# A change to a kernel

A Trainium2 kernel in raw Bass. Each change is traced through the code before it is run; then its result is given, and at the end why.

## The inputs

From the reference program:

~~~python
D_MODEL = 2048
BATCH = 1
SEQ = 256
DEPTH = 2
MIX = D_MODEL
D_MLA = MIX // 2
D_CONV = MIX - D_MLA
N_HEADS = 8
NOPE_DIM = 128
ROPE_DIM = 64
V_DIM = D_MLA // N_HEADS
QK_DIM = NOPE_DIM + ROPE_DIM
Q_LORA = 512
KV_LORA = 256
ROPE_THETA = 10000.0
Q_BLOCK = 128
CONV_K = 31
IN_COLS = Q_LORA + KV_LORA + ROPE_DIM + D_MLA + 2 * D_CONV + D_CONV
EPS = 1e-6
DEPTH_2 = 1
GRID_W = 64
D_MIX = D_MODEL
NH_A = 4
DH_A = D_MIX // 2 // NH_A
W_A = NH_A * DH_A
NH_B = 8
DH_B = (D_MIX - W_A) // NH_B
W_B = NH_B * DH_B
CHUNK = 64
WIN_ROWS_MAX = 8
WIN_COLS = 16
D_FF = ((8 * D_MODEL // 3 + 255) // 256) * 256
CONV_W = 3
N_MOD = 6
N_GATES = 4 * NH_A
IN_SIZES = (W_A, W_A, W_A, W_A, N_GATES, W_B, W_B, W_B)
IN_COLS_2 = sum(IN_SIZES)
IN_SPLITS = tuple(int(s) for s in np.cumsum(IN_SIZES)[:-1])
_drawn_inputs = setup_inputs
def setup_inputs(seed=0):
    out = dict(first_inputs(seed))
    for name, value in second_inputs(seed + 1).items():
        if name != "x":
            out[name + "_2"] = value
    return out
def setup_inputs(seed=0):
    import zlib
    import numpy as np
    out = dict(_drawn_inputs(seed))
    spreads = {}
    factors = {'ada_b': 2.794,
     'q_lat_g': 8.0,
     'kv_lat_g': 3.987,
     'q_norm_g': 8.0,
     'k_norm_g': 8.0,
     'glu_b': 8.0,
     'dw_b': 5.653,
     'conv_ln_g': 3.042,
     'conv_ln_b': 8.0,
     'b_pw': 5.612,
     'g_norm1_2': 8.0,
     'g_head_a_2': 45.2,
     'rpb_2': 8.0,
     'g_norm2_2': 8.0,
     'conv_b_2': 23.698,
     'g_final_2': 8.595}
    for name, (base, spread) in spreads.items():
        noise = np.random.default_rng([zlib.crc32(name.encode()), seed]).standard_normal(out[name].shape)
        drawn = base * np.exp(spread * noise) if base else spread * noise
        out[name] = __import__('jax').numpy.asarray(drawn.astype(out[name].dtype))
    for name, factor in factors.items():
        out[name] = (out[name] * factor).astype(out[name].dtype)
    return out
~~~

## The kernel

This version passes the check below. Parts that the changes do not touch are left out, as marked.

~~~python
from contextlib import ExitStack
import math
import concourse.bass as bass
from concourse import mybir
F32 = mybir.dt.float32
F32R = mybir.dt.float32r
I32 = mybir.dt.int32
ALU = mybir.AluOpType
ACT = mybir.ActivationFunctionType
AX_X = mybir.AxisListType.X
P = 128
T = 256
TT = T // P
DM = 2048
KT = DM // P
LAYERS = 2
NH = 8
NOPE, ROPE, QLORA, KVLORA = 128, 64, 512, 256
QK = NOPE + ROPE
HALF = ROPE // 2
DC = 1024
CT = DC // P
TAPS = 31
NHA, DHA = 4, 256
DFF = 5632
FT = DFF // P
GRID = 64
ROWS = T // GRID
WIN_ROWS, WIN_COLS = 8, 16
EPS = 1e-6
FAR = -1e30
CB = 256
UK = 8
UNIT = UK * CB
RAW, PARTS = 4, 2
GROUP = 2048
PAD = 2 * GRID - 1
ROPE_THETA = 10000.0
ROUND = 1.5 * 2.0 ** 23
PI_IN = 3.1415925
TWO_PI = (6.28125, 1.93500518798828125e-3, 3.01991598195675e-7)
class Product:
    def __init__(self, name, weights, blocks, cols, units, body, kind, hi, lo, col, ada=None):
        self.name, self.weights, self.blocks, self.cols = name, weights, blocks, cols
        self.units, self.body, self.kind, self.hi, self.lo = units, body, kind, hi, lo
        self.col, self.ada = col, ada
        self.u0 = self.b0 = 0
    def unit(self, i, k, u):
        per = self.body * len(self.units)
        fixed = self.u0 + k * len(self.units) + u
        return i * per + fixed, fixed
def program(nc, a, out):
    ctx = ExitStack()
    base = -(-nc.sbuf_base // 32) * 32
    with ctx:
        def at(name, kb, shape, dt=F32):
            return nc.alloc_sbuf_tensor_at(name, shape, dt, offset=base + int(kb * 1024))
        def sem(name):
            return ctx.enter_context(nc.semaphore(name))
        def bank(name):
            return ctx.enter_context(nc.psum_tensor(name, [P, 512], F32))
# ... lines 62 to 65 left out
        h_hi = at("h_hi", 80, [P, KT, T], F32R)
        h_lo = at("h_lo", 96, [P, KT, T], F32R)
        un_hi = at("un_hi", 80, [P, CT, T], F32R)
        un_lo = at("un_lo", 88, [P, CT, T], F32R)
# ... lines 70 to 86 left out
        pos_i = at("pos_i", 118 + 704 / 1024, [P, TT], I32)
        pos_f = at("pos_f", 118 + 736 / 1024, [P, TT])
        W0 = 118.75
        ada_raw = at("ada_raw", W0, [P, 2, GROUP])
        ada_acc = at("ada_acc", W0 + 16, [P, GROUP])
        causal = at("causal", W0 + 24, [P, TT, T])
        g_qk = at("g_qk", W0 + 26, [P, LAYERS, 2, QK])
# ... lines 94 to 102 left out
        UW = TAPS - 1 + T
# ... lines 104 to 155 left out
        G_hi = at("G_hi", W0, [P, FT, T], F32R)
        G_lo = at("G_lo", W0 + 44, [P, FT, T], F32R)
# ... lines 158 to 164 left out
        rpb_pad = nc.dram_tensor("rpb_pad", [NH * (2 * WIN_ROWS - 1), PAD], F32).ap()
        w_loaded = [sem(f"w_loaded{s}") for s in range(RAW)]
        g_free = [sem("g_free0"), sem("g_free1")]
        ada_loaded = [sem("ada_loaded0"), sem("ada_loaded1")]
        w_hi_done = sem("w_hi_done")
        w_split = sem("w_split")
        w_used = sem("w_used")
        ada_used = sem("ada_used")
        const_loaded = sem("const_loaded")
        x_loaded = sem("x_loaded")
        c_loaded = sem("c_loaded")
        ident_zero = sem("ident_zero")
# ... lines 177 to 179 left out
        silu_done = sem("silu_done")
# ... lines 181 to 235 left out
        gate_bias_loaded = sem("gate_bias_loaded")
        sel_done = sem("sel_done")
        glu_tap = sem("glu_tap")
        full = [(0, UK), (UK, UK)]
        prods = []
        def product(*args, **kw):
            g = Product(*args, **kw)
            if prods:
                g.u0 = prods[-1].u0 + prods[-1].blocks * len(prods[-1].units)
                g.b0 = prods[-1].b0 + prods[-1].blocks
            prods.append(g)
            return g
        def plain(start):
            return lambda i, k, B: start + (i * B + k) * CB
        O_ROPE, O_GATE = QLORA + KVLORA, QLORA + KVLORA + ROPE
        O_U, O_CG = O_GATE + DC, O_GATE + 3 * DC
        G = {}
        for l in range(LAYERS):
            wi = a["w_in"][l]
            G["lat", l] = product("lat", wi, 3, CB, full, 3, "a", h_hi, h_lo, plain(0))
            G["krope", l] = product("krope", wi, 1, ROPE, full, 1, "b", h_hi, h_lo, plain(O_ROPE))
            G["u", l] = product("u", wi, 8, CB, full, 2, "a", h_hi, h_lo,
                                lambda i, k, B: O_U + i * CB + (1 - k) * DC, ada=(2 + 3 * l, 0, 2))
            G["gate", l] = product("gate", wi, 4, CB, full, 2, "a", h_hi, h_lo, plain(O_GATE),
                                   ada=(3 + 3 * l, 0, 2))
            G["cgate", l] = product("cgate", wi, 4, CB, full, 2, "a", h_hi, h_lo, plain(O_CG),
                                    ada=(3 + 3 * l, 8, 2))
            G["pw", l] = product("pw", a["w_pw"][l], 4, CB, [(0, 8)], 4, "a", un_hi, un_lo, plain(0))
            G["q", l] = product("q", a["w_q_up"][l], 4, 2 * QK, [(0, 4)], 4, "b",
                                lat_hi[:, 0:4, :], lat_lo[:, 0:4, :],
                                lambda i, k, B: (i * B + k) * 2 * QK)
            G["kv", l] = product("kv", a["w_kv_up"][l], 8, CB, [(0, 2)], 4, "b",
                                 lat_hi[:, 4:6, :], lat_lo[:, 4:6, :], plain(0))
            G["out", l] = product("out", a["w_out"][l], 8, CB, full, 2, "a", h_hi, h_lo, plain(0),
                                  ada=(4 + 3 * l, 0, 2))
        w2 = a["w_in_2"][0]
        O_KA, O_VA, O_OA, O_G = DC, 2 * DC, 3 * DC, 4 * DC
        O_QB = O_G + 4 * NHA
        G["qb"] = product("qb", w2, 4, CB, full, 2, "a", h_hi, h_lo, plain(O_QB), ada=(8, 0, 2))
        G["kb"] = product("kb", w2, 4, CB, full, 2, "a", h_hi, h_lo, plain(O_QB + DC), ada=(8, 8, 2))
        G["vb"] = product("vb", w2, 4, CB, full, 2, "b", h_hi, h_lo, plain(O_QB + 2 * DC))
        G["qa"] = product("qa", w2, 4, CB, full, 2, "a", h_hi, h_lo, plain(0), ada=(9, 0, 2))
        G["ka"] = product("ka", w2, 4, CB, full, 2, "a", h_hi, h_lo, plain(O_KA), ada=(9, 8, 2))
        G["va"] = product("va", w2, 4, CB, full, 2, "b", h_hi, h_lo, plain(O_VA), ada=(10, 0, 2))
        G["oa"] = product("oa", w2, 4, CB, full, 2, "a", h_hi, h_lo, plain(O_OA), ada=(10, 8, 2))
        G["mg"] = product("mg", w2, 1, 4 * NHA, full, 1, "b", h_hi, h_lo, plain(O_G))
        G["out2"] = product("out2", a["w_out_2"][0], 8, CB, full, 2, "a", h_hi, h_lo, plain(0),
                            ada=(11, 0, 2))
        G["up"] = product("up", a["w_up_2"][0], 2 * FT // 2, CB, full, 2, "a", h_hi, h_lo,
                          lambda i, k, B: i * CB + (1 - k) * DFF)
        G["down"] = product("down", a["w_down_2"][0], 8, CB,
                            [(k, min(UK, FT - k)) for k in range(0, FT, UK)], 2, "a", G_hi, G_lo,
                            plain(0))
        after = {id(g): n for g, n in zip(prods, prods[1:] + [None])}
        PA, PB, PC = 236, 348, 476
# ... lines 291 to 303 left out
        USE = {n: i for i, n in enumerate(uses)}
        def stat_write(pe, use):
            if USE[use]:
                pe.wait_ge(stat_read, USE[use])
        def stat_wait(e, use):
            e.wait_ge(stat_ready, USE[use] + 1)
        X_TR, PAR_TR, QK_TR, Y_TR = 0, 8, [11, 27], 43
# ... lines 311 to 315 left out
        par_sources.append([a["g_head_a_2"][0], a["g_norm2_2"][0], a["g_final_2"], a["conv_b_2"][0], a["conv_w_2"][0, 0]])
        par_sources.append([a["conv_w_2"][0, 1], a["conv_w_2"][0, 2]])
        n_const = sum(len(v) for v in par_sources) + 3 * LAYERS + 2
        def bodies(e, g, step):
            n = g.blocks // g.body
            if n > 1:
                with e.Fori(0, n) as i:
                    for k in range(g.body):
                        step(i, k)
            else:
                for k in range(g.body):
                    step(0, k)
        def ahead(e, g, prep, finish):
            n = g.blocks // g.body
            follower = after[id(g)]
            def one(i, k, last):
                if k + 1 < g.body:
                    prep(g, i, k + 1)
                elif not last:
                    prep(g, i + 1, 0)
                elif follower is not None and len(follower.units) <= PARTS:
                    prep(follower, 0, 0)
                finish(i, k)
                if last and follower is not None and len(follower.units) > PARTS:
                    prep(follower, 0, 0)
            if n > 1:
                with e.Fori(0, n - 1) as i:
                    for k in range(g.body):
                        one(i, k, False)
            for k in range(g.body):
                one(n - 1, k, k == g.body - 1)
        def wait_loaded(e, g, i, k, u):
            per, fixed = g.body * len(g.units), g.unit(0, k, u)[1]
            e.wait_ge(w_loaded[fixed % RAW], i * (16 * per // RAW) + 16 * (fixed // RAW + 1))
        def wait_full(e, g, i, k):
            e.wait_ge(w_used, g.unit(i, k, len(g.units) - 1)[0] + 1)
        def wait_out(e, g):
            for p in range(2):
                e.wait_ge(g_free[p], 2 * ((g.b0 + g.blocks + 1 - p) // 2))
        def half(g, k, q):
            cols = T if g.kind == "a" else g.cols
            return banks_g[(g.b0 + k) % 2][q][:, 0:cols]
        def freed(ins, g, k):
            ins.then_inc(g_free[(g.b0 + k) % 2], 1)
        def wait_read(e, g, i, k, q):
            e.wait_ge(g_free[(g.b0 + k) % 2], i * g.body + (2 * ((g.b0 + k) // 2) + q + 1))
        def tile_of(t, i, k, q, B, first=0):
            return t[:, bass.ds(i * (2 * B) + (2 * k + q + first), 1), :].rearrange("p a b -> p (a b)")
        def col_of(t, i, k, q, B, first):
            return t[:, bass.ds(i * (2 * B) + (2 * k + q + first), 1)]
        def ada_parts(g, i, k):
            if g.ada is not None:
                n, m0, per = g.ada
                for s in range(per):
                    fixed = m0 + per * k + s
                    yield n, i * (per * g.body) + fixed, i * (per * g.body // 2), fixed
        block = ctx.enter_context(nc.Block())
        @block.sync
        def _(sp):
            def ada_load(n, m, slot):
                w, grp, _ = groups[n]
                src = w.rearrange("(p m) n -> p m n", m=KT)[:, bass.ds(m, 1), grp * GROUP:(grp + 1) * GROUP]
                sp.dma_start(ada_raw[:, slot:slot + 1, :], src).then_inc(ada_loaded[slot], 16)
            def load(g, i, k):
                for u, (k0, nk) in enumerate(g.units):
                    n, fixed = g.unit(i, k, u)
                    if fixed >= RAW:
                        sp.wait_ge(w_split, n - RAW + 1)
                    src = g.weights.rearrange("(k p) n -> p k n", p=P)[
                        :, k0:k0 + nk, bass.ds(g.col(i, k, g.body), g.cols)]
                    dst = w_raw[:, fixed % RAW, 0:nk * g.cols].rearrange("p (k n) -> p k n", k=nk)
                    sp.dma_start(dst, src).then_inc(w_loaded[fixed % RAW], 16)
                for n, m, _, fixed in ada_parts(g, i, k):
                    sp.wait_ge(ada_used, m + 17 * n)
                    ada_load(n, m, fixed % 2)
            for n in range(2):
                for m in range(KT):
                    if n or m >= 2:
                        sp.wait_ge(ada_used, 17 * n + m)
                    ada_load(n, m, m % 2)
            for g in prods:
                if g is G["up"]:
                    load(g, 0, 0)
                    n = g.blocks // g.body
                    with sp.Fori(0, n - 1) as i:
                        load(g, i, 1)
                        load(g, i + 1, 0)
                    load(g, n - 1, 1)
                else:
                    bodies(sp, g, lambda i, k: load(g, i, k))
            for b in range(8):
                sp.wait_ge(tr_read, Y_TR + b + 1)
                t, c = b // 4, b % 4
                sp.dma_start(out[0, t * P:(t + 1) * P, c * 512:(c + 1) * 512],
                             y_tok[:, t, c * 512:(c + 1) * 512]).then_inc(stored, 16)
            sp.wait_ge(stored, 16 * 8)
        @block.gpsimd
        def _(pool):
            steps = [0]
            def link(ins):
                steps[0] += 1
                ins.then_inc(pool_step, 1)
                pool.wait_ge(pool_step, steps[0])
            pool.memset(ident[:], 0.0).then_inc(ident_zero, 1)
            pool.wait_ge(ident_zero, 1)
            pool.affine_select(out=ident[:], in_=ident[:], compare_op=ALU.not_equal, fill=1.0, base=0,
                               pattern=[[-1, P]], channel_multiplier=1).then_inc(ident_done, 1)
            pool.memset(eps_t[:], EPS)
            pool.memset(ones[:], 1.0).then_inc(ones_done, 1)
            link(pool.memset(causal[:], 0.0))
            for t in range(TT):
                ins = pool.affine_select(out=causal[:, t, :], in_=causal[:, t, :], compare_op=ALU.is_ge,
                                         fill=FAR, base=P * t, pattern=[[-1, T]], channel_multiplier=1)
            ins.then_inc(mask_done, 1)
            wait_out(pool, G["out", LAYERS - 1])
            link(pool.memset(lower[:], 0.0))
            for t in range(TT):
                ins = pool.affine_select(out=lower[:, t, :], in_=lower[:, t, :], compare_op=ALU.is_ge,
                                         fill=FAR, base=-P * t, pattern=[[1, T]], channel_multiplier=-1)
            ins.then_inc(mask_done, 1)
            nrow = NH * (2 * WIN_ROWS - 1)
            link(pool.memset(zrow[:], 0.0))
            pool.dma_start(rpb_pad, zrow[0:nrow, 0:PAD]).then_inc(pad_stored, 16)
            pool.wait_ge(pad_stored, 16)
            mid = GRID - WIN_COLS
            pool.dma_start(rpb_pad[:, mid:mid + 2 * WIN_COLS - 1],
                           a["rpb_2"][0].rearrange("h r c -> (h r) c")).then_inc(pad_stored, 16)
            pool.wait_ge(pad_stored, 32)
            for r in range(ROWS):
                g0 = GRID * (r % 2)
                for h in range(NH):
                    src = bass.AP(rpb_pad.tensor, (h * (2 * WIN_ROWS - 1) + WIN_ROWS - 1 - r) * PAD,
                                  [[1, GRID], [PAD, ROWS], [1, GRID]])
                    pool.dma_start(bias[g0:g0 + GRID, r // 2, h], src).then_inc(bias_loaded, 16)
            pool.wait_ge(bias_loaded, 16 * ROWS * NH)
            every = bias[:].rearrange("p t h r c -> p (t h r) c")
            nv, near, outer = 2 * NH * ROWS, WIN_COLS // 2, GRID - WIN_COLS
            for g0 in range(0, P, GRID):
                left = every[g0:g0 + GRID, :, 0:outer]
                link(pool.affine_select(out=left, in_=left, compare_op=ALU.is_ge, fill=FAR,
                                        base=near - (GRID - 1), pattern=[[0, nv], [1, outer]],
                                        channel_multiplier=1))
                right = every[g0:g0 + GRID, :, WIN_COLS:GRID]
                ins = pool.affine_select(out=right, in_=right, compare_op=ALU.is_ge, fill=FAR,
                                        base=(GRID - 1) + near - 1 - WIN_COLS,
                                        pattern=[[0, nv], [-1, outer]], channel_multiplier=-1)
                ins.then_inc(bias_masked, 1)
            wait_out(pool, G["mg"])
            link(pool.memset(sel[:], 0.0))
            link(pool.affine_select(out=sel[:], in_=sel[:], compare_op=ALU.not_equal, fill=1.0, base=0,
                                    pattern=[[-1, NHA], [0, P]], channel_multiplier=1))
            pool.dma_start(g_bias[:], a["b_gates_2"][0].rearrange("(k r) -> r k", r=NHA),
                           allow_slow_non_contiguous=True).then_inc(gate_bias_loaded, 16)
            pool.memset(one_row[:], 1.0).then_inc(sel_done, 1)
        @block.scalar
        def _(act):
            steps = [0]
            def link(ins):
                steps[0] += 1
                ins.then_inc(act_step, 1)
                act.wait_ge(act_step, steps[0])
# ... lines 477 to 494 left out
            def tr_copy(n, dst):
                act.wait_ge(tr_ready, n + 1)
                sz = 1
                for d in dst.shape[1:]:
                    sz *= d
                src = ring3[n % 3][0:dst.shape[0], 0:sz]
                if len(dst.shape) == 3:
                    src = src.rearrange("p (a b) -> p a b", b=dst.shape[2])
                act.activation(dst, src, ACT.Copy).then_inc(tr_read, 1)
            for b in range(8):
                tr_copy(X_TR + b, xT[:, 2 * b:2 * b + 2, :])
# ... lines 506 to 508 left out
            act.wait_ge(rope_reduced, 1)
            act.activation(sinT[:], wrap[:, 0], ACT.Sin)
            act.activation(cosT[:], wrap[:, 1], ACT.Sin).then_inc(rope_done, 1)
            def prep(g, i, k):
                for u, (k0, nk) in enumerate(g.units):
                    n, fixed = g.unit(i, k, u)
                    if fixed >= PARTS:
                        act.wait_ge(w_used, n - PARTS + 1)
                    wait_loaded(act, g, i, k, u)
                    sz = nk * g.cols
                    act.activation(w_hi[:, fixed % PARTS, 0:sz], w_raw[:, fixed % RAW, 0:sz],
                                   ACT.Copy).then_inc(w_hi_done, 1)
            def none(i, k):
                pass
            def halves(g, dst, func, bias_of=None, view=lambda x: x):
                def finish(i, k):
                    wait_full(act, g, i, k)
                    for q in range(2):
                        kw = {} if bias_of is None else {"bias": bias_of(i, k, q)}
                        freed(act.activation(dst(i, k, q), view(half(g, k, q)), func, **kw), g, k)
                ahead(act, g, prep, finish)
            def norm(r, buf, shift):
                if r == 0:
                    act.wait_ge(tr_read, X_TR + 8)
                else:
                    wait_out(act, [G["out", 0], G["out", 1], G["out2"], G["down"]][r - 1])
                for j in range(4):
                    act.activation(buf[:, 4 * j:4 * j + 4, :], xT[:, 4 * j:4 * j + 4, :],
                                   ACT.Square).then_inc(sq_ready, 1)
                stat_wait(act, f"norm{r}")
                act.activation(rstd[:, 0, :], stat[:, 0:T], ACT.Sqrt, scale=1.0 / DM,
                               bias=eps_t[:]).then_inc(stat_read, 1)
                if shift is not None:
                    for t in range(KT):
                        act.wait_ge(t_ready, KT * r + t + 1)
                        act.activation(h_hi[:, t, :], buf[:, t, :], ACT.Identity,
                                       bias=mod[:, shift, t:t + 1]).then_inc(h_hi_ready, 1)
            def attention(at_, lg, pt):
                def exps(n):
                    act.wait_ge(max_ready, n + 1)
                    s = n % 2
                    for t in range(TT):
                        ins = act.activation(lg[:, s, t, :], lg[:, s, t, :], ACT.Exp, bias=negmax[:, s, t:t + 1],
                                             accum_out=sums[:, s, t:t + 1])
                    ins.then_inc(exp_ready, 1)
                exps(NH * at_)
                for h in range(NH):
# ... lines 556 to 559 left out
                    act.activation(pt[:, n % 2], bankT[:].rearrange("p (t q) -> p t q", t=TT),
                                   ACT.Copy).then_inc(pt_out, 1)
            def split_mix(n, src):
                for j in range(4):
                    act.activation(h_hi[:, 4 * j:4 * j + 4, :], src[:, 4 * j:4 * j + 4, :],
                                   ACT.Copy).then_inc(mix_hi_done, 1)
            prep(prods[0], 0, 0)
            for l in range(LAYERS):
# ... lines 568 to 573 left out
                def gate_of_u(i, k, g=g, l=l, p0=p0):
                    if k == 1:
                        return
                    wait_full(act, g, i, k)
                    wait_read(act, g, i - 1, 1, 1)
                    for q in range(2):
                        ins = act.activation(sig[:, q, :], half(g, k, q), ACT.Sigmoid,
                                             bias=par[:, bass.ds(i * 2 + p0 + 78 + q, 1)])
                        freed(ins, g, k)
# ... lines 583 to 602 left out
                link(ins)
                act.activation(un_hi[:], conv[:], ACT.Copy).then_inc(un_hi_done, 1)
                ahead(act, G["pw", l], prep, none)
                halves(G["q", l], lambda i, k, q: q_tok[:, q, 2 * k:2 * k + 2, :], ACT.Copy,
                       view=lambda x: x.rearrange("p (h d) -> p h d", h=2))
                g = G["kv", l]
                def kv_out(i, k, g=g):
                    wait_full(act, g, i, k)
                    for q in range(2):
                        src = half(g, k, q)
                        act.activation(k_tok[:, q, bass.ds(i * g.body + k, 1), 0:NOPE].rearrange("p a b -> p (a b)"),
                                       src[:, 0:NOPE], ACT.Copy)
                        freed(act.activation(v_tok[:, q, bass.ds(i * (g.body * P) + k * P, P)],
                                             src[:, NOPE:2 * NOPE], ACT.Copy), g, k)
# ... lines 617 to 625 left out
                act.wait_ge(o_read, NH * (l + 1))
                wait_out(act, G["pw", l])
                split_mix(l, mixsrc)
                ahead(act, G["out", l], prep, none)
            norm(2, scr2, 6)
            flip = lambda x: x.rearrange("p (r c) -> p r c", c=GRID)
            halves(G["qb"], lambda i, k, q: flip(tile_of(qbT, i, k, q, 2))[:, :, ::-1], ACT.Copy, view=flip)
            halves(G["kb"], lambda i, k, q: tile_of(kbT, i, k, q, 2), ACT.Copy)
# ... lines 634 to 636 left out
            halves(G["qa"], lambda i, k, q: tile_of(qaT, i, k, q, 2), ACT.Copy)
            halves(G["ka"], lambda i, k, q: tile_of(kaT, i, k, q, 2), ACT.Copy)
            halves(G["va"], lambda i, k, q: va_tok[:, q, bass.ds(i * (2 * CB) + k * CB, CB)], ACT.Copy)
            halves(G["oa"], lambda i, k, q: tile_of(oaT, i, k, q, 2), ACT.Sigmoid)
# ... lines 641 to 673 left out
            def glu_act(i, k, g=g):
                for q in range(2):
                    if k == 0:
                        wait_read(act, g, i, 0, q)
                        act.activation(glu[:, q, :], glu[:, q, :], ACT.Gelu,
                                       bias=par[:, bass.ds(i * 2 + PB + 40 + q, 1)]).then_inc(glu_out, 1)
                    else:
                        wait_read(act, g, i, 1, q)
                        act.activation(tile_of(G_hi, i, 0, q, 1), glu[:, q, :], ACT.Copy).then_inc(G_hi_done, 1)
            ahead(act, g, prep, glu_act)
            ahead(act, G["down"], prep, none)
# ... lines 685 to 688 left out
        def _(dve):
            steps = [0]
            def link(ins):
                steps[0] += 1
                ins.then_inc(dve_step, 1)
                dve.wait_ge(dve_step, steps[0])
            def ada_zero(n):
                ada_zeroed = dve.memset(ada_acc[:], 0.0)
                ada_zeroed.then_inc(ada_used, 1)
            def ada_add(n, m, slot, load_count):
                dve.wait_ge(ada_loaded[slot], load_count)
                dve.wait_ge(ada_used, m + 17 * n + 1)
                dve.scalar_tensor_tensor(out=ada_acc[:], in0=ada_raw[:, slot, :],
                                         scalar=c_act[:, 0 if n < 6 else 1, bass.ds(m, 1)],
                                         in1=ada_acc[:], op0=ALU.mult, op1=ALU.add).then_inc(ada_used, 1)
            def mod_out(n):
                stat_wait(dve, f"mod{n}")
                b = groups[n][2]
                ins = dve.tensor_tensor(mod[:, n, :], stat[:, 0:KT], par[:, b:b + KT], ALU.add)
                ins.then_inc(stat_read, 1)
                dve.wait_ge(stat_read, USE[f"mod{n}"] + 1)
            def ada_start(n):
                ada_zero(n)
                for m in range(KT):
                    ada_add(n, m, m % 2, 16 * ((KT * n + m) // 2 + 1))
            def prep(g, i, k):
                for u, (k0, nk) in enumerate(g.units):
                    n, fixed = g.unit(i, k, u)
                    dve.wait_ge(w_hi_done, n + 1)
                    sz = nk * g.cols
                    dve.tensor_tensor(w_lo[:, fixed % PARTS, 0:sz], w_raw[:, fixed % RAW, 0:sz],
                                      w_hi[:, fixed % PARTS, 0:sz].bitcast(F32), ALU.subtract).then_inc(w_split, 1)
            def through(g, finish=None):
                def both(i, k):
                    for n, m, half_i, fixed in ada_parts(g, i, k):
                        ada_add(n, m, fixed % 2, half_i * 16 + 16 * ((KT * n + fixed) // 2 + 1))
                    if finish is not None:
                        finish(i, k)
                if g.ada is not None and g.ada[1] == 0:
                    ada_zero(g.ada[0])
                ahead(dve, g, prep, both)
            def norm(r, buf, gain, scale, shift):
                if scale is not None:
                    link(dve.scalar_tensor_tensor(out=gainA[:], in0=mod[:, scale, :], scalar=1.0,
                                                  in1=par[:, gain:gain + KT], op0=ALU.add, op1=ALU.mult))
                    per_tile = gainA[:]
                else:
                    per_tile = par[:, gain:gain + KT]
                dve.wait_ge(stat_read, USE[f"norm{r}"] + 1)
                link(dve.reciprocal(rstd[:, 0, :], rstd[:, 0, :]))
                for t in range(KT):
                    ins = dve.scalar_tensor_tensor(out=buf[:, t, :], in0=xT[:, t, :], scalar=per_tile[:, t:t + 1],
                                                   in1=rstd[:, 0, :], op0=ALU.mult, op1=ALU.mult)
                    ins.then_inc(t_ready, 1)
                if shift is not None:
                    for t in range(KT):
                        dve.wait_ge(h_hi_ready, KT * r + t + 1)
                        dve.scalar_tensor_tensor(out=h_lo[:, t, :], in0=buf[:, t, :], scalar=mod[:, shift, t:t + 1],
                                                 in1=h_hi[:, t, :].bitcast(F32), op0=ALU.add,
                                                 op1=ALU.subtract).then_inc(h_ready, 1)
            def attention(at_, lg, scale, mask_of, finish):
                def soft(h):
                    n = NH * at_ + h
                    dve.wait_ge(scores_ready, n + 1)
                    s = n % 2
                    link(dve.scalar_tensor_tensor(out=lg[:, s], in0=bankS[:].rearrange("p (t k) -> p t k", t=TT),
                                                  scalar=scale, in1=mask_of(h), op0=ALU.mult, op1=ALU.add))
                    link(dve.reduce_max(negmax[:, s, :], lg[:, s], AX_X))
                    dve.tensor_scalar(negmax[:, s, :], negmax[:, s, :], -1.0, None, ALU.mult).then_inc(max_ready, 1)
                def normalise(h):
                    n = NH * at_ + h
                    dve.wait_ge(exp_ready, n + 1)
                    s = n % 2
                    link(dve.reciprocal(rsums[:, s, :], sums[:, s, :]))
                    for t in range(TT):
                        ins = dve.tensor_scalar(lg[:, s, t, :], lg[:, s, t, :], rsums[:, s, t:t + 1], None, ALU.mult)
                    ins.then_inc(p_ready, 1)
                def output(h):
                    dve.wait_ge(o_ready, NH * at_ + h + 1)
                    finish(h).then_inc(o_read, 1)
                soft(0)
                for h in range(NH):
# ... lines 771 to 775 left out
                output(NH - 1)
            def split_mix(n, src):
                for j in range(4):
                    dve.wait_ge(mix_hi_done, 4 * n + j + 1)
                    dve.tensor_tensor(h_lo[:, 4 * j:4 * j + 4, :], src[:, 4 * j:4 * j + 4, :],
                                      h_hi[:, 4 * j:4 * j + 4, :].bitcast(F32), ALU.subtract).then_inc(mix_ready, 1)
            def residual(g, n):
                def finish(i, k):
                    wait_full(dve, g, i, k)
                    for q in range(2):
                        x = tile_of(xT, i, k, q, 2)
                        ins = dve.scalar_tensor_tensor(out=x, in0=half(g, k, q), scalar=col_of(mod[:, n, :], i, k, q, 2, 0),
                                                       in1=x, op0=ALU.mult, op1=ALU.add)
                        freed(ins, g, k)
                return finish
# ... lines 791 to 805 left out
            link(dve.tensor_tensor(turns, turns, cosT[:], ALU.add))
            dve.tensor_scalar(turns, turns, PI_IN, -PI_IN, ALU.min, ALU.max).then_inc(rope_reduced, 1)
            dve.wait_ge(tr_read, PAR_TR + 3)
            mod_out(0)
# ... lines 810 to 819 left out
                def value_of_u(i, k, g=g, l=l, p0=p0):
                    if k == 0:
                        return
                    wait_full(dve, g, i, k)
                    wait_read(dve, g, i, 0, 1)
                    for q in range(2):
                        dst = u_pad[:, bass.ds(i * 2 + q, 1), TAPS - 1:UW].rearrange("p a b -> p (a b)")
                        ins = dve.scalar_tensor_tensor(out=dst, in0=half(g, k, q),
                                                       scalar=par[:, bass.ds(i * 2 + p0 + 70 + q, 1)],
                                                       in1=sig[:, q, :], op0=ALU.add, op1=ALU.mult)
                        freed(ins, g, k)
# ... lines 831 to 872 left out
                def pw_out(i, k, g=g, p0=p0):
                    wait_full(dve, g, i, k)
                    for q in range(2):
                        c = 2 * k + q
                        freed(dve.scalar_tensor_tensor(out=cgate[:, c, :], in0=half(g, k, q),
                                                       scalar=par[:, p0 + 110 + c:p0 + 111 + c], in1=cgate[:, c, :],
                                                       op0=ALU.add, op1=ALU.mult), g, k)
# ... lines 880 to 944 left out
            for h in range(NHA):
# ... lines 946 to 955 left out
                for d in range(2):
# ... lines 957 to 967 left out
                    dve.wait_ge(num_read, n + 1)
                dve.tensor_tensor(hA[:, 2 * h:2 * h + 2, :], hA[:, 2 * h:2 * h + 2, :], htmp[:], ALU.add).then_inc(hA_done, 1)
                dve.wait_ge(hA_done, h + 1)
            dve.wait_ge(stat_read, USE[f"hA{NHA - 1}"] + 1)
# ... lines 972 to 982 left out
            def glu_dve(i, k, g=g):
                wait_full(dve, g, i, k)
                for q in range(2):
                    if k == 0:
                        src, acc = half(g, k, q), glu[:, q, :]
                        w = [par[:, bass.ds(i * 2 + first + q, 1)] for first in (PB + 84, PC, PC + FT)]
                        dve.tensor_scalar(acc, src, w[1], None, ALU.mult).then_inc(glu_tap, 1)
                        dve.wait_ge(glu_tap, i * 4 + 2 * q + 1)
                        dve.scalar_tensor_tensor(out=acc[:, 1:T], in0=src[:, 0:T - 1], scalar=w[0], in1=acc[:, 1:T],
                                                 op0=ALU.mult, op1=ALU.add).then_inc(glu_tap, 1)
                        dve.wait_ge(glu_tap, i * 4 + 2 * q + 2)
                        ins = dve.scalar_tensor_tensor(out=acc[:, 0:T - 1], in0=src[:, 1:T], scalar=w[2],
# ... lines 995 to 1000 left out
                if k == 1:
                    for q in range(2):
                        dve.wait_ge(G_hi_done, i * 2 + q + 1)
                        dve.tensor_tensor(tile_of(G_lo, i, 0, q, 1), glu[:, q, :],
                                          tile_of(G_hi, i, 0, q, 1).bitcast(F32), ALU.subtract).then_inc(G_ready, 1)
                    dve.wait_ge(G_ready, i * 2 + 2)
            through(g, glu_dve)
# ... lines 1008 to 1010 left out
        def _(pe):
            def multiply(g, ready=None):
                def step(i, k):
                    b = g.b0 + k
                    if b >= 2:
                        pe.wait_ge(g_free[b % 2], i * g.body + 2 * (b // 2))
                    for u, (k0, nk) in enumerate(g.units):
                        n, fixed = g.unit(i, k, u)
# ... lines 1019 to 1035 left out
            def summed(use, tiles, cols=T):
                stat_write(pe, use)
                for n, x in enumerate(tiles):
                    last = pe.matmul(stat[:, 0:cols], ones[:], x, start=(n == 0), stop=(n == len(tiles) - 1))
                last.then_inc(stat_ready, 1)
            def reduce_mod(n):
                pe.wait_ge(ada_used, 17 * (n + 1))
                stat_write(pe, f"mod{n}")
                for t in range(KT):
                    last = pe.matmul(stat[:, t:t + 1], ada_acc[:, t * P:(t + 1) * P], ones[:, 0:1], start=True, stop=True)
                last.then_inc(stat_ready, 1)
            def norm(r, buf):
                stat_write(pe, f"norm{r}")
                for t in range(KT):
                    if t % 4 == 0:
                        pe.wait_ge(sq_ready, 4 * r + t // 4 + 1)
                    last = pe.matmul(stat[:, 0:T], ones[:], buf[:, t, :], start=(t == 0), stop=(t == KT - 1))
                last.then_inc(stat_ready, 1)
            def tr_bank(n):
                if n >= 3:
                    pe.wait_ge(tr_read, n - 2)
                return ring3[n % 3]
            def attention(at_, scores, v_of, lg, pt):
                def score(h):
                    if h:
                        pe.wait_ge(max_ready, NH * at_ + h)
                    scores(h).then_inc(scores_ready, 1)
# ... lines 1063 to 1141 left out
                def scores(h):
                    for t in range(TT):
                        o = bankS[:, t * T:(t + 1) * T]
                        pe.matmul(o, qnT[:, h, t * P:(t + 1) * P], knT[:, h, :], start=True, stop=False)
                        last = pe.matmul(o, qrT[:, h, t * P:(t + 1) * P], krT[:, h, :],
                                         start=False, stop=True)
                    return last
# ... lines 1149 to 1159 left out
            def scores2(h):
                for t in range(TT):
                    last = pe.matmul(bankS[:, t * T:(t + 1) * T], qbT[:, h, t * P:(t + 1) * P], kbT[:, h, :],
                                     start=True, stop=True)
                return last
# ... lines 1165 to 1235 left out
_INS = ["x", "c", "positions", "ada_w", "ada_b", "norm_g", "w_in", "q_lat_g", "w_q_up", "kv_lat_g", "w_kv_up",
# ... lines 1237 to 1239 left out
def kernel(**inputs):
# ... lines 1241 to 1246 left out
    a = {n[3:]: nc.dram_tensor(n, v.shape, mybir.dt.from_np(v.dtype), kind="ExternalInput").ap()
         for n, v in arrays.items()}
    out = nc.dram_tensor("out_0", (1, T, DM), F32, kind="ExternalOutput").ap()
# ... lines 1250 to 1253 left out
~~~

## The check

Each version is built for the chip and then run in the instruction-level simulator with its race detector on. The run must end, and the outputs must be finite and agree with the reference within bounds. A version can fail by a data race, a semaphore race, a deadlock, NaN or inf, wrong values, a read of memory that it has not written, or a refusal by the build. The simulator fills memory that was never written with NaN and refuses most reads of bytes that still belong to an earlier tile. The race detector takes semaphore waits and drains, with what follows from them, as order. Queue order serves between TensorE's matmuls and transposes, except in the row-tile case below; on another engine it does not order a compute instruction's write after an earlier compute instruction's read, whatever the distance. It also counts as data races, when nothing orders them, two engines on one PSUM bank and 32-partition quadrant, reads included; two matmuls from different row tiles of one tiling mode into one bank and quadrant; and two Pool instructions in which different Q7 cores both read or both write the same 16 partitions, the cores being counted from each operand's start partition. A wait on an engine's compute instruction covers its earlier compute instructions. Most reads of SBUF or PSUM bytes last written under another tensor's name are refused, padding included.

## Change 1, to the kernel above

~~~diff
--- before.py
+++ after.py
@@ -30,10 +30,13 @@
 EPS = 1e-6
 FAR = -1e30
 CB = 256
-UK = 8
+UK = 4
 UNIT = UK * CB
-RAW, PARTS = 4, 2
+RAW, PARTS = 8, 4
 GROUP = 2048
+AC = 1024
+AU = KT * GROUP // AC
+ASLOTS = 4
 PAD = 2 * GRID - 1
 ROPE_THETA = 10000.0
 ROUND = 1.5 * 2.0 ** 23
@@ -87,7 +90,7 @@
         pos_i = at("pos_i", 118 + 704 / 1024, [P, TT], I32)
         pos_f = at("pos_f", 118 + 736 / 1024, [P, TT])
         W0 = 118.75
-        ada_raw = at("ada_raw", W0, [P, 2, GROUP])
+        ada_raw = at("ada_raw", W0, [P, ASLOTS, AC])
         ada_acc = at("ada_acc", W0 + 16, [P, GROUP])
         causal = at("causal", W0 + 24, [P, TT, T])
         g_qk = at("g_qk", W0 + 26, [P, LAYERS, 2, QK])
@@ -165,11 +168,12 @@
         rpb_pad = nc.dram_tensor("rpb_pad", [NH * (2 * WIN_ROWS - 1), PAD], F32).ap()
         w_loaded = [sem(f"w_loaded{s}") for s in range(RAW)]
         g_free = [sem("g_free0"), sem("g_free1")]
-        ada_loaded = [sem("ada_loaded0"), sem("ada_loaded1")]
+        ada_loaded = [sem(f"ada_loaded{s}") for s in range(ASLOTS)]
         w_hi_done = sem("w_hi_done")
         w_split = sem("w_split")
         w_used = sem("w_used")
         ada_used = sem("ada_used")
+        ada_zeroed = sem("ada_zeroed")
         const_loaded = sem("const_loaded")
         x_loaded = sem("x_loaded")
         c_loaded = sem("c_loaded")
@@ -236,7 +240,7 @@
         gate_bias_loaded = sem("gate_bias_loaded")
         sel_done = sem("sel_done")
         glu_tap = sem("glu_tap")
-        full = [(0, UK), (UK, UK)]
+        full = [(k, UK) for k in range(0, KT, UK)]
         prods = []
         def product(*args, **kw):
             g = Product(*args, **kw)
@@ -255,36 +259,36 @@
             G["lat", l] = product("lat", wi, 3, CB, full, 3, "a", h_hi, h_lo, plain(0))
             G["krope", l] = product("krope", wi, 1, ROPE, full, 1, "b", h_hi, h_lo, plain(O_ROPE))
             G["u", l] = product("u", wi, 8, CB, full, 2, "a", h_hi, h_lo,
-                                lambda i, k, B: O_U + i * CB + (1 - k) * DC, ada=(2 + 3 * l, 0, 2))
+                                lambda i, k, B: O_U + i * CB + (1 - k) * DC, ada=(2 + 3 * l, 0))
             G["gate", l] = product("gate", wi, 4, CB, full, 2, "a", h_hi, h_lo, plain(O_GATE),
-                                   ada=(3 + 3 * l, 0, 2))
+                                   ada=(3 + 3 * l, 0))
             G["cgate", l] = product("cgate", wi, 4, CB, full, 2, "a", h_hi, h_lo, plain(O_CG),
-                                    ada=(3 + 3 * l, 8, 2))
-            G["pw", l] = product("pw", a["w_pw"][l], 4, CB, [(0, 8)], 4, "a", un_hi, un_lo, plain(0))
-            G["q", l] = product("q", a["w_q_up"][l], 4, 2 * QK, [(0, 4)], 4, "b",
+                                    ada=(3 + 3 * l, 16))
+            G["pw", l] = product("pw", a["w_pw"][l], 4, CB, full[0:2], 4, "a", un_hi, un_lo, plain(0))
+            G["q", l] = product("q", a["w_q_up"][l], 4, 2 * QK, [(0, 2), (2, 2)], 4, "b",
                                 lat_hi[:, 0:4, :], lat_lo[:, 0:4, :],
                                 lambda i, k, B: (i * B + k) * 2 * QK)
-            G["kv", l] = product("kv", a["w_kv_up"][l], 8, CB, [(0, 2)], 4, "b",
+            G["kv", l] = product("kv", a["w_kv_up"][l], 8, CB, [(0, 2)], 8, "b",
                                  lat_hi[:, 4:6, :], lat_lo[:, 4:6, :], plain(0))
             G["out", l] = product("out", a["w_out"][l], 8, CB, full, 2, "a", h_hi, h_lo, plain(0),
-                                  ada=(4 + 3 * l, 0, 2))
+                                  ada=(4 + 3 * l, 0))
         w2 = a["w_in_2"][0]
         O_KA, O_VA, O_OA, O_G = DC, 2 * DC, 3 * DC, 4 * DC
         O_QB = O_G + 4 * NHA
-        G["qb"] = product("qb", w2, 4, CB, full, 2, "a", h_hi, h_lo, plain(O_QB), ada=(8, 0, 2))
-        G["kb"] = product("kb", w2, 4, CB, full, 2, "a", h_hi, h_lo, plain(O_QB + DC), ada=(8, 8, 2))
+        G["qb"] = product("qb", w2, 4, CB, full, 2, "a", h_hi, h_lo, plain(O_QB), ada=(8, 0))
+        G["kb"] = product("kb", w2, 4, CB, full, 2, "a", h_hi, h_lo, plain(O_QB + DC), ada=(8, 16))
         G["vb"] = product("vb", w2, 4, CB, full, 2, "b", h_hi, h_lo, plain(O_QB + 2 * DC))
-        G["qa"] = product("qa", w2, 4, CB, full, 2, "a", h_hi, h_lo, plain(0), ada=(9, 0, 2))
-        G["ka"] = product("ka", w2, 4, CB, full, 2, "a", h_hi, h_lo, plain(O_KA), ada=(9, 8, 2))
-        G["va"] = product("va", w2, 4, CB, full, 2, "b", h_hi, h_lo, plain(O_VA), ada=(10, 0, 2))
-        G["oa"] = product("oa", w2, 4, CB, full, 2, "a", h_hi, h_lo, plain(O_OA), ada=(10, 8, 2))
+        G["qa"] = product("qa", w2, 4, CB, full, 2, "a", h_hi, h_lo, plain(0), ada=(9, 0))
+        G["ka"] = product("ka", w2, 4, CB, full, 2, "a", h_hi, h_lo, plain(O_KA), ada=(9, 16))
+        G["va"] = product("va", w2, 4, CB, full, 2, "b", h_hi, h_lo, plain(O_VA), ada=(10, 0))
+        G["oa"] = product("oa", w2, 4, CB, full, 2, "a", h_hi, h_lo, plain(O_OA), ada=(10, 16))
         G["mg"] = product("mg", w2, 1, 4 * NHA, full, 1, "b", h_hi, h_lo, plain(O_G))
         G["out2"] = product("out2", a["w_out_2"][0], 8, CB, full, 2, "a", h_hi, h_lo, plain(0),
-                            ada=(11, 0, 2))
+                            ada=(11, 0))
         G["up"] = product("up", a["w_up_2"][0], 2 * FT // 2, CB, full, 2, "a", h_hi, h_lo,
                           lambda i, k, B: i * CB + (1 - k) * DFF)
         G["down"] = product("down", a["w_down_2"][0], 8, CB,
-                            [(k, min(UK, FT - k)) for k in range(0, FT, UK)], 2, "a", G_hi, G_lo,
+                            [(k * FT // 12, (k + 1) * FT // 12 - k * FT // 12) for k in range(12)], 2, "a", G_hi, G_lo,
                             plain(0))
         after = {id(g): n for g, n in zip(prods, prods[1:] + [None])}
         PA, PB, PC = 236, 348, 476
@@ -316,6 +320,8 @@
         par_sources.append([a["g_head_a_2"][0], a["g_norm2_2"][0], a["g_final_2"], a["conv_b_2"][0], a["conv_w_2"][0, 0]])
         par_sources.append([a["conv_w_2"][0, 1], a["conv_w_2"][0, 2]])
         n_const = sum(len(v) for v in par_sources) + 3 * LAYERS + 2
+        def none(i, k):
+            pass
         def bodies(e, g, step):
             n = g.blocks // g.body
             if n > 1:
@@ -330,11 +336,11 @@
             follower = after[id(g)]
             def one(i, k, last):
                 if k + 1 < g.body:
-                    prep(g, i, k + 1)
+                    prep(g, i, k + 1, (g, i, k))
                 elif not last:
-                    prep(g, i + 1, 0)
+                    prep(g, i + 1, 0, (g, i, k))
                 elif follower is not None and len(follower.units) <= PARTS:
-                    prep(follower, 0, 0)
+                    prep(follower, 0, 0, (g, i, k))
                 finish(i, k)
                 if last and follower is not None and len(follower.units) > PARTS:
                     prep(follower, 0, 0)
@@ -363,20 +369,25 @@
             return t[:, bass.ds(i * (2 * B) + (2 * k + q + first), 1), :].rearrange("p a b -> p (a b)")
         def col_of(t, i, k, q, B, first):
             return t[:, bass.ds(i * (2 * B) + (2 * k + q + first), 1)]
-        def ada_parts(g, i, k):
-            if g.ada is not None:
-                n, m0, per = g.ada
-                for s in range(per):
-                    fixed = m0 + per * k + s
-                    yield n, i * (per * g.body) + fixed, i * (per * g.body // 2), fixed
+        def ada_piece(g, i, k, u):
+            n, j0 = g.ada
+            fixed = j0 + k * len(g.units) + u
+            per = g.body * len(g.units)
+            return n, i * per + fixed, i * (per // 2) + fixed // 2, fixed, i * (per // ASLOTS) + ((AU * n + fixed) // ASLOTS + 1)
         block = ctx.enter_context(nc.Block())
         @block.sync
         def _(sp):
-            def ada_load(n, m, slot):
+            def ada_load(n, m, fixed):
                 w, grp, _ = groups[n]
-                src = w.rearrange("(p m) n -> p m n", m=KT)[:, bass.ds(m, 1), grp * GROUP:(grp + 1) * GROUP]
+                slot, c0 = fixed % ASLOTS, grp * GROUP + fixed % 2 * AC
+                src = w.rearrange("(p m) n -> p m n", m=KT)[:, bass.ds(m, 1), c0:c0 + AC]
                 sp.dma_start(ada_raw[:, slot:slot + 1, :], src).then_inc(ada_loaded[slot], 16)
-            def load(g, i, k):
+            def load(g, i, k, beside=None):
+                pieces = 0 if beside is None or beside[0].ada is None else len(beside[0].units)
+                def piece(u):
+                    n, j, m, fixed, _ = ada_piece(*beside, u)
+                    sp.wait_ge(ada_used, j + (AU * n - ASLOTS + 1))
+                    ada_load(n, m, fixed)
                 for u, (k0, nk) in enumerate(g.units):
                     n, fixed = g.unit(i, k, u)
                     if fixed >= RAW:
@@ -385,24 +396,18 @@
                         :, k0:k0 + nk, bass.ds(g.col(i, k, g.body), g.cols)]
                     dst = w_raw[:, fixed % RAW, 0:nk * g.cols].rearrange("p (k n) -> p k n", k=nk)
                     sp.dma_start(dst, src).then_inc(w_loaded[fixed % RAW], 16)
-                for n, m, _, fixed in ada_parts(g, i, k):
-                    sp.wait_ge(ada_used, m + 17 * n)
-                    ada_load(n, m, fixed % 2)
+                    if u < pieces:
+                        piece(u)
+                for u in range(len(g.units), pieces):
+                    piece(u)
             for n in range(2):
-                for m in range(KT):
-                    if n or m >= 2:
-                        sp.wait_ge(ada_used, 17 * n + m)
-                    ada_load(n, m, m % 2)
+                for j in range(AU):
+                    if n or j >= ASLOTS:
+                        sp.wait_ge(ada_used, AU * n + j - ASLOTS + 1)
+                    ada_load(n, j // 2, j)
+            load(prods[0], 0, 0)
             for g in prods:
-                if g is G["up"]:
-                    load(g, 0, 0)
-                    n = g.blocks // g.body
-                    with sp.Fori(0, n - 1) as i:
-                        load(g, i, 1)
-                        load(g, i + 1, 0)
-                    load(g, n - 1, 1)
-                else:
-                    bodies(sp, g, lambda i, k: load(g, i, k))
+                ahead(sp, g, load, none)
             for b in range(8):
                 sp.wait_ge(tr_read, Y_TR + b + 1)
                 t, c = b // 4, b % 4
@@ -509,7 +514,7 @@
             act.wait_ge(rope_reduced, 1)
             act.activation(sinT[:], wrap[:, 0], ACT.Sin)
             act.activation(cosT[:], wrap[:, 1], ACT.Sin).then_inc(rope_done, 1)
-            def prep(g, i, k):
+            def prep(g, i, k, beside=None):
                 for u, (k0, nk) in enumerate(g.units):
                     n, fixed = g.unit(i, k, u)
                     if fixed >= PARTS:
@@ -518,8 +523,6 @@
                     sz = nk * g.cols
                     act.activation(w_hi[:, fixed % PARTS, 0:sz], w_raw[:, fixed % RAW, 0:sz],
                                    ACT.Copy).then_inc(w_hi_done, 1)
-            def none(i, k):
-                pass
             def halves(g, dst, func, bias_of=None, view=lambda x: x):
                 def finish(i, k):
                     wait_full(act, g, i, k)
@@ -693,14 +696,16 @@
                 ins.then_inc(dve_step, 1)
                 dve.wait_ge(dve_step, steps[0])
             def ada_zero(n):
-                ada_zeroed = dve.memset(ada_acc[:], 0.0)
-                ada_zeroed.then_inc(ada_used, 1)
-            def ada_add(n, m, slot, load_count):
-                dve.wait_ge(ada_loaded[slot], load_count)
-                dve.wait_ge(ada_used, m + 17 * n + 1)
-                dve.scalar_tensor_tensor(out=ada_acc[:], in0=ada_raw[:, slot, :],
+                dve.memset(ada_acc[:], 0.0).then_inc(ada_zeroed, 1)
+                dve.wait_ge(ada_zeroed, n + 1)
+            def ada_add(n, j, m, fixed, rounds):
+                slot, acc = fixed % ASLOTS, ada_acc[:, fixed % 2 * AC:(fixed % 2 + 1) * AC]
+                dve.wait_ge(ada_loaded[slot], rounds * 16)
+                if n or j >= 2:
+                    dve.wait_ge(ada_used, j + (AU * n - 1))
+                dve.scalar_tensor_tensor(out=acc, in0=ada_raw[:, slot, :],
                                          scalar=c_act[:, 0 if n < 6 else 1, bass.ds(m, 1)],
-                                         in1=ada_acc[:], op0=ALU.mult, op1=ALU.add).then_inc(ada_used, 1)
+                                         in1=acc, op0=ALU.mult, op1=ALU.add).then_inc(ada_used, 1)
             def mod_out(n):
                 stat_wait(dve, f"mod{n}")
                 b = groups[n][2]
@@ -709,24 +714,24 @@
                 dve.wait_ge(stat_read, USE[f"mod{n}"] + 1)
             def ada_start(n):
                 ada_zero(n)
-                for m in range(KT):
-                    ada_add(n, m, m % 2, 16 * ((KT * n + m) // 2 + 1))
-            def prep(g, i, k):
+                for j in range(AU):
+                    ada_add(n, j, j // 2, j, (AU * n + j) // ASLOTS + 1)
+            def prep(g, i, k, beside=None):
+                pieces = 0 if beside is None or beside[0].ada is None else len(beside[0].units)
                 for u, (k0, nk) in enumerate(g.units):
                     n, fixed = g.unit(i, k, u)
                     dve.wait_ge(w_hi_done, n + 1)
                     sz = nk * g.cols
                     dve.tensor_tensor(w_lo[:, fixed % PARTS, 0:sz], w_raw[:, fixed % RAW, 0:sz],
                                       w_hi[:, fixed % PARTS, 0:sz].bitcast(F32), ALU.subtract).then_inc(w_split, 1)
-            def through(g, finish=None):
-                def both(i, k):
-                    for n, m, half_i, fixed in ada_parts(g, i, k):
-                        ada_add(n, m, fixed % 2, half_i * 16 + 16 * ((KT * n + fixed) // 2 + 1))
-                    if finish is not None:
-                        finish(i, k)
+                    if u < pieces:
+                        ada_add(*ada_piece(*beside, u))
+                for u in range(len(g.units), pieces):
+                    ada_add(*ada_piece(*beside, u))
+            def through(g, finish=none):
                 if g.ada is not None and g.ada[1] == 0:
                     ada_zero(g.ada[0])
-                ahead(dve, g, prep, both)
+                ahead(dve, g, prep, finish)
             def norm(r, buf, gain, scale, shift):
                 if scale is not None:
                     link(dve.scalar_tensor_tensor(out=gainA[:], in0=mod[:, scale, :], scalar=1.0,
@@ -1039,7 +1044,7 @@
                     last = pe.matmul(stat[:, 0:cols], ones[:], x, start=(n == 0), stop=(n == len(tiles) - 1))
                 last.then_inc(stat_ready, 1)
             def reduce_mod(n):
-                pe.wait_ge(ada_used, 17 * (n + 1))
+                pe.wait_ge(ada_used, AU * (n + 1))
                 stat_write(pe, f"mod{n}")
                 for t in range(KT):
                     last = pe.matmul(stat[:, t:t + 1], ada_acc[:, t * P:(t + 1) * P], ones[:, 0:1], start=True, stop=True)
~~~

### Trace

1. Hunks in order.
- Constants: UK 8→4, UNIT 2048→1024, RAW 4→8, PARTS 2→4. New: AC=1024, AU=16·2048/1024=32, ASLOTS=4.
- `ada_raw` becomes [P,4,1024]. `ada_loaded` grows to four semaphores, and `ada_zeroed` is new.
- `full` becomes four units of 4. pw gets two units, q two units of 2, kv body 8, down twelve units. The `ada` tuples lose their third entry.
- `none` moves outward. `ahead` passes `beside`. `ada_parts` becomes `ada_piece`.
- Sync: `load` interleaves ada pieces, and `ahead` replaces `bodies`.
- Scalar: `prep` takes `beside`.
- Vector: `ada_zero`, `ada_add`, `prep` and `through` change.
- Tensor: `reduce_mod` waits for 32(n+1).

2. Space and unit sizes. `ada_raw` takes 4·1024·4 = 16 KiB, as 2·2048·4 did, so `ada_acc` at W0+16 still begins at its end. RAW·UNIT = 8192 and PARTS·UNIT = 4096, both unchanged. The declarations of `w_raw`, `w_hi` and `w_lo` are left out, but they are indexed by these constants. Largest slices: 4·256 = 1024 for full; q 2·384 = 768; kv 512. For down, k·44//12 gives 0,3,7,11,14,18,22,25,29,33,36,40,44, so units are 3 or 4 tiles, at most 1024 columns, and they cover all 44. pw covers 8 tiles and q covers 4. Every slice fits its slot.

3. Do the static slots `fixed % RAW` survive a runtime i? A looped product needs body·units to be a multiple of 8. u, gate, cgate, out, qb through oa, out2 and up give 2·4 = 8; down gives 24. lat (12), krope and mg (4), pw (8), q (8) and kv (8, the reason for body 8) run one trip. `wait_loaded` adds i·16·8/8 = 16 per trip, or 48 for down, which is one or three refills per slot. Slots modulo PARTS=4 hold as well. kv's finish uses `i * g.body + k` with i=0, k 0..7, so `k_tok` and `v_tok` columns are right, and `wait_read` and `wait_out` count blocks, which are unchanged.

4. Weight buffers. A reload waits `w_split >= n-7`, meaning unit n-8 was split. The split itself waits `w_hi_done >= n+1`, so both readers of the raw slot are finished. `w_hi` is rewritten after `w_used >= n-3`, so PE has used unit n-4; `w_lo` is written after the `w_hi_done` that follows this. At most one DMA per slot is in flight, so a w_loaded count cannot be filled by a later load.

5. Could the lookahead now lock? For a four-unit block b, ACT's prep needs unit u of block b-1 used. PE's block b-1 needs its bank freed by block b-3, and both finishers ran finish(b-3) and finish(b-2) before prep(b). That is satisfiable.
- kv to out: out unit 3 needs kv block 7 used, whose bank was freed by block 5, finished earlier.
- krope to u: u units 0..3 need krope units 0..3, and krope's finish is not needed for that.
- cgate to pw: pw units 0 and 1 need cgate block 3 units 0 and 1.
- up to down: 12 > 4, so prep comes after the last finish. Within down, units 4..11 of block b+1 need units 0..7 of the same block, for which PE needs the bank of b-1, already finished.
Nothing in the printed waits closes a cycle. The body of `step` is left out.

6. Are ada pieces covered exactly once? For u, `fixed` = 0 + 4k+u and j = 8i+fixed: trip 0 gives 0..7, trip 1 gives 8..15, the last (i=3) gives 24..31. gate gives 0..15 with i 0..1, and cgate 16..31. out and out2 match u; qb/kb, qa/ka and va/oa match gate/cgate. Each block is `beside` once: in the loop `Fori(0, n-1)` or in the static tail, whose last block goes with the follower. The dropped branch (follower above PARTS) occurs only after up, which has no ada. m = 4i+fixed//2, so i=1, fixed=5 gives j=13, m=6 = 13//2. Column offset `fixed % 2 * AC` picks the half, on the load and on `acc` alike.

7. Load counts. rounds = 2i + (32n+fixed)//4+1. n=2, j=0: 17, and slot 0 took 8+8 loads from n=0,1 plus this one. i=3, fixed=7: 6+17+1 = 24 for j=31, J=95, and 95//4+1 = 24. The count agrees at both ends.

8. Slot reuse on the sync side: `j + (AU*n - ASLOTS + 1)` = J-3, so piece J-4 is finished. Before n=0, j=4 no wait is needed. J=4 waits 1; J=61 waits 58. The next DMA into a slot therefore follows the vector read, which itself followed the previous completion count.

9. Accumulator order. `ada_add` waits `j + (AU*n - 1)` = J-1, so J-2, the last piece to write the same half, has landed. J-1 may be in flight but writes the other half. n=0, j=0 and 1 skip this, but `ada_zero` has waited `ada_zeroed >= 1`. For n>0 the memset is again waited for at n+1; the calls run 0,1 (ada_start), 2,3,4,5,6,7, then 8..11, so the count is right.

10. Does the memset overtake PE's reading of `ada_acc`? `reduce_mod` waits for 32(n+1), then stat_ready rises, and `mod_out` waits for it before the next product's zero. The exact call positions are left out, but the pieces still fall inside `through(g)`; they now run in prep before the last finish rather than after, so they move no later than that call. The memset no longer counts into `ada_used`, and every printed threshold was rewritten from 17 to 32.

11. Sync against vector order. Sync: unit (b+1,u), piece (b,u), next u; then the surplus pieces. Vector: split (b+1,u), add (b,u), the same order. pw after cgate: units 0 and 1 with pieces 0 and 1, then pieces 2 and 3 on both queues. Each sync wait names a strictly earlier vector item (unit n-8, piece J-4), and each vector item needs only items already issued. `load(prods[0], 0, 0)` supplies the first block, which `ahead` does not. No deadlock follows.

12. Names and operands. `none` is defined before all engine bodies; `through`'s default now is that function, and an explicit None in a left-out call is unlikely. `bodies` remains for other users. `prep(g, i+1, 0, ...)` gives affine offsets of a kind the scalar queue already used. The vector operands are [P,1024] fp32 SBUF tiles on all partitions with a [P,1] scalar, which are legal. Seven semaphores are added; the full count is left out.

13. Later overlays: `G_hi` starts at W0 over `ada_raw`. The last pieces (n=11) are loaded beside up's first block and added before out2's last residual, whose freed banks precede norm 3 and every up result, so `G_hi` writes come after. The sums keep the order of m per column, so values should agree.

14. Weighing: no fault was found. The riskiest new access is the vector read-modify-write of a half of `ada_acc` two pieces behind, closed by `dve.wait_ge(ada_used, j + (AU*n - 1))` together with the `ada_zeroed` wait. The remaining doubt lies in the left-out `step` and declarations. The forecast is a pass.

Verdict before the run: it passes the check (chance of passing: 88 in 100).

### Result

The version passed the check.

## Why change 1 passed

A near version failed with a data race:

~~~text
RaceCondition: Single-core race (core 0)
READ(ada_acc_77) without proper synchronization with prior op WRITE(ada_acc_77) which is DVE instruction #1, but this READ is only synchronized with DVE instructions through #0.
Prior Instruction I-5790 : DVE Memset wait:S[silu_done]>=1 out=[dt.float32@ada_acc_77_set:[[2048, 128], [1, 2048]]] mode=Const constant=0  update:S[ada_used]++1
[cut]
~~~

From that version to this one (the hunks that bear on the fault; 6 others are left out):

~~~diff
--- before.py
+++ after.py
@@ -174,4 +174,5 @@
         w_used = sem("w_used")
         ada_used = sem("ada_used")
+        ada_zeroed = sem("ada_zeroed")
         const_loaded = sem("const_loaded")
         x_loaded = sem("x_loaded")
@@ -698,10 +697,11 @@
                 dve.wait_ge(dve_step, steps[0])
             def ada_zero(n):
-                ada_zeroed = dve.memset(ada_acc[:], 0.0)
-                ada_zeroed.then_inc(ada_used, 1)
+                dve.memset(ada_acc[:], 0.0).then_inc(ada_zeroed, 1)
+                dve.wait_ge(ada_zeroed, n + 1)
             def ada_add(n, j, m, fixed, rounds):
                 slot, acc = fixed % ASLOTS, ada_acc[:, fixed % 2 * AC:(fixed % 2 + 1) * AC]
                 dve.wait_ge(ada_loaded[slot], rounds * 16)
-                dve.wait_ge(ada_used, j + (AU + 1) * n)
+                if n or j >= 2:
+                    dve.wait_ge(ada_used, j + (AU * n - 1))
                 dve.scalar_tensor_tensor(out=acc, in0=ada_raw[:, slot, :],
                                          scalar=c_act[:, 0 if n < 6 else 1, bass.ds(m, 1)],
~~~

The easiest place to break was the first piece of each group, where `ada_add` reads `ada_acc` just after `ada_zero` clears it.

In the near version the memset counted into `ada_used`, and `ada_add` waited `j + (AU + 1) * n`. With AU=32 the memset of group n is increment 33n+1, but piece j=0 waits only 33n. For n=0 that is 0, which is met at once. From j=1 on, the wait does cover the memset. The message names the memset with `S[ada_used]++1` as DVE instruction #1, and a READ of `ada_acc` synchronised only through #0. The reader is not printed; it is likely the add of n=0, j=0.

The deciding rule comes from the check's description and the message: Vector queue order alone does not order a read after a write. The Trainium skill's VectorE page likewise says that the pipeline drain does not make a same-engine read-after-write safe, and it names a semaphore among the things that do.

In this version the memset increments `ada_zeroed`, and `dve.wait_ge(ada_zeroed, n + 1)` holds every later Vector instruction. `ada_used` then counts pieces alone: piece J=32n+j waits J-1, so J-2, the last piece to write the same half, is done. The two skipped waits, n=0 with j=0 and 1, need only the memset. The original kernel was protected by the `+ 1` in `m + 17 * n + 1`.

On a chip. No chip run of this version is shown, and a pass in the simulator leaves that open.

The trace in hindsight. The forecast was right. Step 9 decided it: it tied the skipped waits to `ada_zeroed >= 1` and the others to J-1, which recount correctly.

Step 10 is false in "they now run in prep before the last finish rather than after": the old `both` called `ada_add` and only then `finish(i, k)`, so the adds already preceded that finish. The conclusion does not depend on it.

Step 10's placement of `reduce_mod`, step 9's order of the `ada_start` calls, step 5's reliance on `step`, and step 12's guesses about `through` callers and the other users of `bodies` rested on left-out lines. The pass settles, for the simulator, the doubts about `step` and the buffer declarations that step 14 kept open.

To carry over. When an accumulator is split so that each add waits one count less, recount the first add of each group against the memset: if the clear shares the counter, the looser threshold can stop covering it.
